# A change to a kernel

A Trainium2 kernel in raw Bass. Each change is traced through the code before it is run; then its result is given, and at the end why.

## The inputs

From the reference program:

~~~python
D_MODEL = 2048
BATCH = 1
SEQ = 256
DEPTH = 1
EPS = 1e-6
SSD_WIDTH = D_MODEL // 2
SSD_HEAD_DIM = 64
SSD_HEADS = SSD_WIDTH // SSD_HEAD_DIM
SSD_GROUPS = 2
SSD_STATE = 128
SSD_CONV = 4
SSD_CHUNK = 128
ATT_WIDTH = D_MODEL - SSD_WIDTH
ATT_HEAD_DIM = 128
ATT_HEADS = ATT_WIDTH // ATT_HEAD_DIM
ATT_KV_HEADS = 4
IDX_HEADS = 16
IDX_HEAD_DIM = 64
IDX_TOPK_MAX = 256
Q_BLOCK = 128
D_FF = 4 * D_MODEL
MIX_WIDTH = SSD_WIDTH + ATT_WIDTH
DT_COL_SCALE = 0.1
N_Z = SSD_WIDTH
N_BC = SSD_GROUPS * SSD_STATE
CONV_CH = SSD_WIDTH + 2 * N_BC
N_DT = SSD_HEADS
N_Q = ATT_HEADS * ATT_HEAD_DIM
N_KV = ATT_KV_HEADS * ATT_HEAD_DIM
N_QI = IDX_HEADS * IDX_HEAD_DIM
N_KI = IDX_HEAD_DIM
N_WI = IDX_HEADS
IN_SIZES = (N_Z, CONV_CH, N_DT, N_Q, N_KV, N_KV, N_QI, N_KI, N_WI)
IN_WIDTH = N_Z + CONV_CH + N_DT + N_Q + 2 * N_KV + N_QI + N_KI + N_WI
N_MIXERS = 4
FOX_HEADS = 16
FOX_HEAD_DIM = D_MODEL // FOX_HEADS
LRU_WIDTH = 2688
LRU_BLOCKS = 16
CONV_WIDTH = 4
LRU_C = 8.0
def setup_inputs(seed=0):
    out = dict(first_inputs(seed))
    for name, value in second_inputs(seed + 1).items():
        if name != "x":
            out[name + "_2"] = value
    return out
def setup_inputs(seed=0):
    import zlib
    import numpy as np
    out = dict(_drawn_inputs(seed))
    spreads = {}
    factors = {'conv_b': 6.945,
     'g_ssd': 12.521,
     'g_q': 8.0,
     'g_k': 8.0,
     'g_kidx': 4.6,
     'g_mlp': 3.274,
     'fox_b_f_2': 24.48,
     'norm_g_2': 8.0}
    for name, (base, spread) in spreads.items():
        noise = np.random.default_rng([zlib.crc32(name.encode()), seed]).standard_normal(out[name].shape)
        drawn = base * np.exp(spread * noise) if base else spread * noise
        out[name] = __import__('jax').numpy.asarray(drawn.astype(out[name].dtype))
    for name, factor in factors.items():
        out[name] = (out[name] * factor).astype(out[name].dtype)
    return out
~~~

## The kernel

This version passes the check below. Parts that the changes do not touch are left out, as marked.

~~~python
from contextlib import ExitStack
import concourse.bass as bass
from concourse import mybir
P = 128
TOK = 256
NT = TOK // P
D = 2048
KT = D // P
EPS = 1e-6
NEG = -1e30
SSD_W, HEADS_S, HD_S, GROUPS, STATE, TAPS = 1024, 16, 64, 2, 128, 4
HPG = HEADS_S // GROUPS
# ... lines 13 to 27 left out
HEADS_F = 16
F = 4 * D
HALF = F // 2
UP = HALF // 512
DOWN = D // 512
HT = HALF // P
# ... lines 34 to 38 left out
SLOTS = HALF // (2 * P)
UNITS = (3, 5, 6, 8, 9, 11, 12)
SUMMED = 2 * len(UNITS)
# ... lines 42 to 52 left out
def hybrid_then_fox(nc, x, g_mix, w_in, conv_w, conv_b, dt_bias, a_log, d_skip, g_ssd, g_q, g_k,
# ... lines 54 to 56 left out
    with ctx:
        def sem(name):
            return ctx.enter_context(nc.semaphore(name))
# ... lines 60 to 87 left out
        def combinations(start, at, which):
            end = start
            for i in which:
                end = summed_blocks(end, at, i)
            return end
        FEW, MORE = range(2), range(2, len(UNITS))
# ... lines 94 to 123 left out
                    [("Z", [P, NT, SSD_W], F32)])
        at = region(at, [("QI", [P, HEADS_I // 2, TOK], F32), ("R", [P, 2, 512], F32)],
                    [("QT", [P, HEADS_A, TOK], F32), ("KTt", [P, KV_A, TOK], F32)])
        at = region(at, [("KI2", [P, NT, 2 * HD_I], F32), ("KIT", [P, TOK], F32), ("SC", [P, 3 * P], F32),
                         ("WK", [P, TOK], F32), ("GT", [P, TOK], F32), ("EQ", [P, TOK], F32),
                         ("CS", [P, TOK], F32), ("M8", [P, 8], F32)],
                    [("Lm", [P, 4, 3 * P], F32), ("V", [P, NT, KV_A * HD], F32)])
        assert combinations(arena, "b", MORE) <= arena + 4 * NT * D
        at = region(arena, [("HB", [P, NT, D], F32)], [("FQ", [P, HEADS_F, TOK], F32)])
        low = region(at, [("hh", [P, HT, TOK], F32R), ("hl", [P, HT, TOK], F32R), ("RB", [P, 2, 512], F32)])
        combinations(low, "g", FEW)
        region(at, [("hh_hl", [P, 2 * HT, TOK], F32)])
        region(at, [("G1", [P, D], F32)])
        at = region(at, [("FK", [P, HEADS_F, TOK], F32)])
        region(at, [("NPf", [P, KT, 2 * HEADS_F], F32R), ("NRf", [P, KT, HEADS_F], F32)])
        low = region(at, [("FV", [P, NT, D], F32), ("PTf", [P, HEADS_F, 3 * P], F32)])
        region(low, [("Lf", [P, 2, 3 * P], F32),
                    ("FS", [P, 10, NT * HEADS_F], F32), ("FB", [P, HEADS_F], F32),
                    ("CT", [HEADS_F, TOK], F32),
                    ("BT", [P, 8, 3 * P], F32), ("Uf", [P, P], F32), ("ONE", [P, P], F32),
                    ("FST", [P, 16], F32), ("RCf", [P, TOK], F32)],
               [("FTT", [2 * HEADS_F, TOK], F32)])
        SM, VB, PR, PC, SQS, DTS, FMm, Um, Vm, MK = (T[n] for n in "SM VB PR PC SQS DTS FMm Um Vm MK".split())
        CB, BM, Y, XD, E, GS, XC, PTm, XDD, ST = (T[n] for n in "CB BM Y XD E GS XC PTm XDD ST".split())
        GR = T["GR"]
        U, Q, K, Z, QI, R, QT, KTt, KI2, KIT = (T[n] for n in "U Q K Z QI R QT KTt KI2 KIT".split())
        SC, WK, GT, EQ, CS, M8, Lm, V = (T[n] for n in "SC WK GT EQ CS M8 Lm V".split())
        HB, FQ, hh, hl, RB, FK, G1, FV, PTf = (T[n] for n in "HB FQ hh hl RB FK G1 FV PTf".split())
        Lf, FS, FB, CT, BT, Uf, ONE = (T[n] for n in "Lf FS FB CT BT Uf ONE".split())
        kept_x = nc.dram_tensor("kept_x", (TOK, D), F32).ap().rearrange("(t p) n -> p t n", p=P)
        kept_turned = nc.dram_tensor("kept_turned", (P, 2 * len(SPILLED), 2, TOK), F32).ap()
        sums = nc.dram_tensor("key_sums", (HEADS_F, TOK), F32).ap()
        FST, G = T["FST"], T["G"]
        narrow = {0: (T["NHm"], T["NRm"], T["NLm"]), 2: (T["NPf"][:, :, 0:HEADS_F], T["NRf"], T["NPf"][:, :, HEADS_F:])}
        NPf = T["NPf"]
        SMT, FTT = T["SMT"], T["FTT"]
        RCm, RCf = T["RCm"], T["RCf"]
        bank = [ctx.enter_context(nc.psum_tensor(f"bank{i}", [P, 512], F32)) for i in range(8)]
        acc = [[bank[0], bank[1]], [bank[2], bank[3]]]
        side = bank[4:8]
        raw_landed = [sem(f"raw_landed{i}") for i in range(4)]
# ... lines 165 to 170 stand in the diff
        x_landed = [sem(f"x_landed{i}") for i in range(8)]
        g_landed = sem("g_landed")
        narrow_landed = sem("narrow_landed")
        narrow_high = sem("narrow_high")
        narrow_low = sem("narrow_low")
        g1_landed = sem("g1_landed")
        vec_landed = sem("vec_landed")
        gs_landed = sem("gs_landed")
        fb_landed = sem("fb_landed")
        sums_stored = sem("sums_stored")
        bias_landed = sem("bias_landed")
        bias_ready = sem("bias_ready")
        x_kept = sem("x_kept")
        x_back = sem("x_back")
        turned_kept = sem("turned_kept")
        turned_back = [sem(f"turned_back{i}") for i in range(2)]
        comb_part = sem("comb_part")
        comb_sums = sem("comb_sums")
        comb_high = sem("comb_high")
        comb_low = sem("comb_low")
        mixed_right = sem("mixed_right")
        mixed_part = sem("mixed_part")
        mixed_sums = sem("mixed_sums")
        mixed_high = sem("mixed_high")
        mixed_low = sem("mixed_low")
        pair_part = sem("pair_part")
        pair_side = sem("pair_side")
        pair_early = sem("pair_early")
        consts_ready = sem("consts_ready")
        pool_order = sem("pool_order")
        dve_order = sem("dve_order")
        act_order = sem("act_order")
        sum_ready = sem("sum_ready")
        ssq_ready = sem("ssq_ready")
        var_ready = sem("var_ready")
        std_ready = sem("std_ready")
        gmix_landed = sem("gmix_landed")
        gains_ready = sem("gains_ready")
        piece_landed = [sem(f"piece_landed{k}") for k in range(KT)]
        piece_high = sem("piece_high")
        opening_low = sem("opening_low")
# ... lines 212 to 252 left out
        B_HALF = UP + 2 * DOWN
        def up_acc(half, n):
            return 2 * n - (1 if half == 0 and n else 0)
        O_DOWN = [up_acc(half, UP) for half in range(2)]
# ... lines 257 to 265 left out
        wide_chunks = ({B_FOX + n for n, (kind, _) in enumerate(FOX) if n and kind in TFORM}
                       | {b0 + half * B_HALF + n for b0 in (B_M1, B_M2) for half in range(2) for n in range(UP)}
                       - narrow_chunks)
        PHASES = {b: (1, 1) for b in narrow_chunks}
        PHASES.update((b, (3, 0)) for b in wide_chunks)
        for b0 in (B_M1, B_M2):
            for half in range(2):
                first = b0 + half * B_HALF + (half == 0)
                lead, rest = ((3, 2), (3, 0)) if half else ((1, 3), (1, 0))
                PHASES.update((b, rest) for b in wide_chunks if first <= b < first + UP)
                PHASES[first, 0] = lead
# ... lines 277 to 328 left out
        def summed_unit(m, half, i):
            return SUMMED * (m // 3) + half * len(UNITS) + i
        def mixed_unit(m, half, c, i):
            return MIXED * (m // 3) + (2 * half + c) * len(UNITS) + i
# ... lines 333 to 336 left out
        def combos(m, i):
            at = "g" if i in FEW else "bx"[m // 3]
            cs, ch, cl = (T[f"{n}{at}{i}"] for n in ("CS", "CH", "CL"))
            tile = 2 * UNITS[i]
# ... lines 341 to 345 left out
        def left(tile, k):
            return P if k == 0 and tile // 2 in UNITS else TOK
        def after_slot(b, s):
            return 4 * b + s + 1
# ... lines 350 to 370 left out
            ins.then_inc(side_free[uses[name][0]], 1)
        def bc(ap, n):
            return ap.unsqueeze(2).broadcast_to([P, ap.shape[1], n])
        def heads(ap, n):
            return ap.rearrange("p (h d) -> p h d", d=n)
        def ctr(k):
            return (slice(0, P), slice(P, 3 * P))[k]
        @block.sync
        def _(sp):
            def chunk(w, b, j, k0, col):
                if not (isinstance(b, int) and b == 0):
                    sp.wait_ge(chunk_used, 4 * b + j - 3)
                src = w[k0 * P:(k0 + 4) * P, col].rearrange("(k p) n -> p k n", p=P)
                sp.dma_start(slot(raw, b, j), src).then_inc(raw_landed[j], 16)
            def panel(w, b, k0, col):
                for j in range(4):
                    chunk(w, b, j, k0 + 4 * j, slice(col, col + 512))
            def turned_part(i):
                k0, k1 = SPILLED[i]
                return XHL[:, k0:k1, :, :].bitcast(F32), kept_turned[:, 2 * i:2 * i + 2, :, :]
            def turned_store(i):
                here, there = turned_part(i)
                sp.dma_start(there, here).then_inc(turned_kept, 16)
            def turned_load(m, i):
                if i == 0:
                    sp.wait_ge(turned_kept, 96 * (m // 3 + 1))
                here, there = turned_part(i)
                sp.dma_start(here, there).then_inc(turned_back[i // 3], 16)
            def half_panels(w, b, col, kept={}, after={}):
                for j in range(4):
                    sp.wait_ge(chunk_used, 4 * b + j - 3)
                    c, r = col + 256 * (j // 2), 8 * P * (j % 2)
                    sp.dma_start(slot(raw, b, j).rearrange("p a (c n) -> p (a c) n", n=256),
                                 w[r:r + 8 * P, c:c + 256].rearrange("(k p) n -> p k n", p=P))\
                      .then_inc(raw_landed[j], 16)
                    if j in kept:
                        at = (slice(0, P), kept[j] // 2, slice(1024 * (kept[j] % 2), 1024 * (kept[j] % 2) + 1024))
                        sp.wait_ge(sum_ready, 12)
                        sp.dma_start(kept_x[at], X[at]).then_inc(x_kept, 16)
                    if j in after:
                        after[j]()
# ... lines 412 to 417 stand in the diff
                    b = b0 + half * B_HALF
# ... lines 419 to 425 stand in the diff
                        if half == 0 and n >= 2:
                            turned_store(n - 2)
                    for c in range(2):
                        for i in range(SLOTS):
                            bi, j = b + UP + 4 * c + i // 4, i % 4
                            sp.wait_ge(chunk_used, 4 * bi + j - 3)
                            r = half * HALF + 2 * P * i
                            sp.dma_start(slot(raw, bi, j).rearrange("p (k c) n -> p k (c n)", k=2),
# ... lines 434 to 446 stand in the diff
            def x_part(i, c0, width):
                cols = slice(c0, c0 + width)
                sp.dma_start(X[:, :, cols], x[0].rearrange("(t p) n -> p t n", p=P)[:, :, cols])\
                  .then_inc(x_landed[i], 16)
            x_part(0, 0, 256)
            for k in range(KT):
                sp.dma_start(slot(raw, B_WIN, k // 4)[:, k % 4, :], w_in[0][k * P:(k + 1) * P, C_QI:C_QI + 512])\
                  .then_inc(piece_landed[k], 16)
                if k % 2 == 0 and k < KT - 2:
                    x_part(k // 2 + 1, 128 * k + 256, 256)
            for n in range(1, len(WIN)):
                for j in range(4):
                    chunk(w_in[0], B_WIN + n, j, 4 * j, slice(WIN[n][1], WIN[n][1] + 512))
                    if n == 1 and j == 2:
                        narrow_weights(w_in[0], narrow[0][1], C_KI, W_KW, 0)
                        narrow_weights(w_in[0], narrow[0][1], C_DT, HEADS_S, W_KW)
            for n in range(DOWN):
                panel(w_out[0], B_WOUT + n, 0, 512 * n)
            mlp(w_up[0], w_down[0], B_M1)
            for n, (kind, col) in enumerate(FOX):
                if kind in TFORM and n:
                    half_panels(fox_w_in[0], B_FOX + n, col)
                else:
                    panel(fox_w_in[0], B_FOX + n, 0, col)
                if n == 0:
                    narrow_weights(fox_w_in[0], narrow[2][1], 3 * D, HEADS_F, 0)
            for n in range(DOWN):
                panel(fox_w_out[0], B_FOUT + n, 0, 512 * n)
                if n == 0:
                    sp.dma_start(G1[:, :], norm_g[0, 1].unsqueeze(0).broadcast_to([P, D])).then_inc(g1_landed, 16)
            mlp(mlp_w1[0], mlp_w2[0], B_M2, norm_g[0, 3])
            for t in range(NT):
                for q in range(4):
                    cols = slice(512 * q, 512 * q + 512)
                    sp.wait_ge(x_final, 4 * t + q + 1)
                    sp.dma_start(out[0, t * P:(t + 1) * P, cols], X[:, t, cols]).then_inc(out_stored, 16)
            sp.wait_ge(out_stored, 128)
        def landed(b, j):
            return 16 * b
        def split(b, j):
            return 4 * b + j - 3
        @block.gpsimd
        def _(pool):
            def causal(t):
                pool.memset(t[:, :], 0.0).then_inc(pool_order, 1)
            def causal_select(t):
                for c in (0, 2 * P):
                    last = pool.affine_select(out=t[:, c:c + P], in_=t[:, c:c + P], compare_op=ALU.is_ge,
                                              fill=NEG, base=0, pattern=[[-1, P]], channel_multiplier=1)
                return last
# ... lines 497 to 520 left out
            pool.wait_ge(chunk_used, 4 * B_FOX)
# ... lines 522 to 547 left out
        def _(act):
# ... lines 549 to 559 left out
            def take_quarter(m, q):
                if m == 1:
                    act.wait_ge(chunk_used, 4 * (B_WOUT + DOWN - 1) + q + 1)
# ... lines 563 to 590 left out
            def square_sums(which, q, src):
                act.wait_ge(ssq_ready, 4 * which + q + 1)
                after(act.activation(junk[:, :], src[0], ACT.Square, accum_out=ssq[:, 0, q:q + 1]))
                act.activation(junk[:, :], src[1], ACT.Square, accum_out=ssq[:, 1, q:q + 1]).then_inc(ssq_ready, 1)
            def squares(which, q):
                if which == 2:
                    act.wait_ge(chunk_used, 4 * (B_FOUT + q) + 4)
                    square_sums(which, q, [acc[(O_FOUT + q) % 2][t][:, :] for t in range(NT)])
                else:
                    act.wait_ge(sum_ready, 4 * (which - which // 3) + q + 1)
                    src = HB if which == 4 else X
                    square_sums(which, q, [src[:, t, 512 * q:512 * q + 512] for t in range(NT)])
# ... lines 603 to 612 left out
            def take(kind, o, n, b):
                if kind in ("xbc", "fq", "fk"):
                    return
                act.wait_ge(chunk_used, 4 * b + 4)
# ... lines 617 to 634 left out
            def mlp(b0, o0, u0, which):
                m = 3 if which == 4 else 1
                def pair_slot(b, half, c, s):
                    if s in UNITS:
                        i = UNITS.index(s)
                        n = mixed_unit(m, half, c, i)
# ... lines 641 to 646 left out
                def whole(u, o, b):
                    act.wait_ge(chunk_used, 4 * b + 4)
# ... lines 649 to 651 left out
                def part(u, o, b, j):
                    act.wait_ge(chunk_used, 4 * b + j + 1)
# ... lines 654 to 664 left out
                def hidden(j, half, n, b):
                    if j >= 2:
                        if half == 0 and n == 0:
                            return
                        u, e, wide, tile = up_acc(half, n), 1, False, 4 * n
                    else:
                        n, b = n - 1, b - 1
                        if n < 0:
                            return
                        u, e, wide, tile = up_acc(half, n + 1) - 1, 3, half == 0 and n == 0, 4 * n + 2
                        if wide:
                            tile = 4 * n
                    o, u = o0 + half * O_HALF + u, u0 + half * U_HALF[0] + u
                    if j % 2:
                        high(u, half, tile, wide)
                        if tile // 2 - 1 in UNITS:
                            i = UNITS.index(tile // 2 - 1)
                            act.wait_ge(comb_sums, summed_unit(m, half, i) + 1)
                            for cs, ch, _ in combos(m, i):
                                ins = act.activation(ch, cs, ACT.Copy)
                            ins.then_inc(comb_high, 1)
                    elif wide:
                        whole(u, o, b)
                    else:
                        part(u, o, b, e)
                for half in range(2):
                    b = b0 + half * B_HALF
                    if half:
                        act.wait_ge(pair_part, parts(m, 0, 1) + 5)
                    for n in range(UP):
                        for j in range(4):
                            if n or j >= (2 if half else 3 if which == 1 else 4):
                                hi(b + n, j)
                            if which == 4 and half == 0 and (n, j) in ((1, 2), (2, 0), (2, 2), (3, 0)):
                                squares(3, (2 * n + j // 2) - 3)
                            hidden(j, half, n, b + n)
                    od = o0 + half * O_HALF + O_DOWN[half]
                    for c in range(2):
                        bp = b + UP + 4 * c
                        for s in range(SLOTS):
                            pair_slot(bp, half, c, s)
# ... lines 706 to 712 stand in the diff
                                    act.activation(RB[:, 0, :], acc[od % 2][0][:, :], ACT.Copy)\
                                       .then_inc(acc_freed[od % 2][0], 1)
                            if half and c and s in (2, 4):
                                squares(which, s // 2 - 1)
                            if half and c and which == 1 and s == 15:
                                take_quarter(2, 0)
                                take_quarter(2, 1)
                    if half == 0:
                        hi(b + UP + 8, 0)
                        hi(b + UP + 8, 1)
            def piece(k):
                act.wait_ge(piece_landed[k], 16)
                h, w = (slot(z, B_WIN, k // 4)[:, k % 4, :] for z in (wh, raw))
                act.activation(h, w, ACT.Copy).then_inc(piece_high, 1)
            def first_squares(q):
                act.wait_ge(x_landed[2 * q], 16)
                act.wait_ge(x_landed[2 * q + 1], 16)
                for t in range(NT):
                    ins = act.activation(junk[:, :], X[:, t, 512 * q:512 * q + 512], ACT.Square,
                                         accum_out=ssq[:, t, q:q + 1])
                    if t < NT - 1 or q < 3:
                        after(ins)
                if q == 3:
                    ins.then_inc(ssq_ready, 1)
            act.dma_start(GR[:, :], g_mix[0].rearrange("(k p) -> k p", p=P)).then_inc(gmix_landed, 16)
            wait_full(act, "gmix")
            free(act.activation(gT[:, 0:KT], side_bank("gmix")[:, 0:KT], ACT.Copy), "gmix")
            wait_emptied(act, "gmix")
            for n in range(8):
                if n == 0:
                    piece(0)
                take_pair(0, n)
                if n:
                    piece(2 * n)
                piece(2 * n + 1)
                if n in (2, 4):
                    first_squares(n // 2 - 1)
            hi(B_WIN + 1, 0)
            first_squares(2)
            first_squares(3)
            def dt_logs(T, asked, told):
# ... lines 754 to 882 left out
            def fox_part(n, j):
                acc_o = fox_acc(n) + j // 2
                act.wait_ge(chunk_used, 4 * (B_FOX + n) + j + 1)
# ... lines 886 to 919 left out
            def fox_high(n):
                act.wait_ge(chunk_used, 4 * (B_FOUT - 1) + n // 2 + 1)
# ... lines 922 to 987 left out
            for t in range(NT):
                if t == 0:
                    act.wait_ge(norm_tokens, 1)
                else:
                    act.wait_ge(chunk_used, 4 * (B_FOUT + DOWN))
# ... lines 993 to 1018 left out
        def _(dve):
# ... lines 1020 to 1101 left out
            def add_panel(o, b, q, dst, scale=None, first=False):
                dve.wait_ge(chunk_used, 4 * b + 4)
                cols = slice(512 * q, 512 * q + 512)
                for t in range(NT):
                    src = acc[o % 2][t][:, :]
                    if first:
# ... lines 1108 to 1114 left out
            def take(kind, o, n, b):
                dve.wait_ge(chunk_used, 4 * b + 4)
# ... lines 1117 to 1172 left out
            def mlp(b0, o0, u0, dst, m):
# ... lines 1174 to 1198 left out
                def hidden(j, half, n):
# ... lines 1200 to 1207 left out
                        u, wide = up_acc(half, n + 1) - 1, half == 0 and n == 0
                        tile = 4 * n if wide else 4 * n + 2
                    o, u = o0 + half * O_HALF + u, u0 + half * U_HALF[0] + u
                    mixed = tile // 2 - 1 in UNITS
                    if j % 2:
                        low(u, half, tile, wide)
                        if mixed:
                            combos_low(half, UNITS.index(tile // 2 - 1))
                    else:
                        if mixed:
                            i = UNITS.index(tile // 2 - 1)
                            combos_sums(half, i, u - 1)
                            dve.wait_ge(comb_sums, summed_unit(m, half, i) + 1)
                        square(u, o, wide)
                def combos_sums(half, i, u):
                    s0, s1, s2, s3 = (combo(m, i, q)[0] for q in range(4))
                    a11, a21, a12, a22 = (RB[:, k, t * P:(t + 1) * P] for k in range(2) for t in range(2))
                    n = summed_unit(m, half, i)
                    if m == 3 and i >= 2:
                        dve.wait_ge(x_kept, 64)
                        dve.wait_ge(ssq_ready, 17)
                    if half:
                        dve.wait_ge(chunk_used, 4 * (b0 + B_HALF))
                    dve.wait_ge(sq_ready, 2 * u + 2)
                    dve.tensor_tensor(s0, a22, a21, ALU.subtract).then_inc(comb_part, 1)
                    dve.tensor_tensor(s2, a21, a11, ALU.subtract)
                    dve.wait_ge(comb_part, 2 * n + 1)
                    dve.tensor_tensor(s1, a11, s0, ALU.add).then_inc(comb_part, 1)
                    dve.wait_ge(comb_part, 2 * n + 2)
                    dve.tensor_tensor(s3, a12, s1, ALU.subtract).then_inc(comb_sums, 1)
                def combos_low(half, i):
                    dve.wait_ge(comb_high, summed_unit(m, half, i) + 1)
                    for cs, ch, cl in combos(m, i):
                        ins = dve.tensor_tensor(cl, cs, ch.bitcast(F32), ALU.subtract)
                    ins.then_inc(comb_low, 1)
                def pair_slot(b, half, c, s):
                    j = s % 4
                    if s not in UNITS:
                        lo(b + s // 4, j)
                        return
                    i = UNITS.index(s)
# ... lines 1249 to 1255 stand in the diff
                    dve.tensor_tensor(w[1], w[1], w[3], ALU.add).then_inc(mixed_right, 1)
                    dve.wait_ge(mixed_right, n + 1)
                    dve.tensor_tensor(t1, w[0], w[1], ALU.add).then_inc(mixed_part, 1)
                    dve.wait_ge(mixed_part, n + 1)
                    dve.tensor_tensor(t0, t1, w[3], ALU.subtract)
                    dve.tensor_tensor(t2, t1, w[2], ALU.add).then_inc(mixed_sums, 1)
                    dve.wait_ge(mixed_sums, n + 1)
                    lo(b + s // 4, j)
                    dve.wait_ge(mixed_high, n + 1)
                    at = i % 2
                    dve.tensor_tensor(TL[at][:, :, :], TS[at][:, :, :], TH[at][:, :, :].bitcast(F32), ALU.subtract)\
                       .then_inc(mixed_low, 1)
                def add(t, c, src, first=False):
                    d = dst[:, t, 512 * c:512 * c + 512]
                    if first:
                        return dve.tensor_scalar(d, src, scale[:, t:t + 1], None, ALU.mult)
                    return dve.scalar_tensor_tensor(out=d, in0=src, scalar=scale[:, t:t + 1], in1=d,
                                                    op0=ALU.mult, op1=ALU.add)
                def products(b, half, c, o):
                    r0, r1 = RB[:, 0, :], RB[:, 1, :]
                    first = m == 3 and half == 0
                    if c:
                        q6, q7, p5 = side[1], side[2], side[3]
                        freed = [(pair_side, 8 * (m // 3) + 4 * half + i + 1) for i in range(4)]
# ... lines 1280 to 1286 stand in the diff
                    add(0, c, r0, first).then_inc(pair_part, 1)
                    dve.wait_ge(*freed[1])
                    dve.wait_ge(pair_part, n + 1)
                    dve.tensor_tensor(r0, r1, p5[:, :], ALU.subtract).then_inc(pair_part, 1)
                    dve.wait_ge(pair_part, n + 2)
                    add(0, c + 1, r0, first).then_inc(pair_part, 1)
                    dve.tensor_tensor(r1, r1, q7[:, :], ALU.add).then_inc(freed[2][0], 1)
                    dve.wait_ge(*freed[2])
                    dve.wait_ge(pair_part, n + 3)
                    dve.tensor_tensor(r0, r1, p5[:, :], ALU.subtract).then_inc(freed[3][0], 1)
                    dve.wait_ge(*freed[3])
                    add(1, c + 1, r0, first).then_inc(pair_part, 1)
                def direct(b, half):
                    n = parts(m, half, 0)
                    dve.wait_ge(chunk_used, 4 * (b + 4))
                    dve.wait_ge(pair_part, n + 4)
                    dve.tensor_tensor(RB[:, 0, :], side[2][:, :], RB[:, 1, :], ALU.subtract).then_inc(pair_part, 1)
                    add(0, 0, side[0][:, :])
                    add(0, 1, side[1][:, :])
                    add(1, 1, side[3][:, :])
                    dve.wait_ge(pair_part, n + 5)
                    add(1, 0, RB[:, 0, :], m == 3 and half == 0).then_inc(pair_part, 1)
                    dve.wait_ge(pair_part, n + 6)
                    if half:
                        for q in range(2):
                            dve.engine_nop().then_inc(sum_ready, 1)
                def direct_first(o, half):
                    dve.wait_ge(pair_early, 2 * (m // 3) + half + 1)
                    dve.wait_ge(pair_part, parts(m, half, 1) + 4)
                    dve.tensor_tensor(RB[:, 0, :], acc[o % 2][1][:, :], RB[:, 1, :], ALU.subtract)\
                       .then_inc(acc_freed[o % 2][1], 1)
                    add(0, 2, acc[o % 2][0][:, :]).then_inc(acc_freed[o % 2][0], 1)
                def direct_last(o, half):
                    dve.wait_ge(acc_freed[o % 2][1], o // 2 + 1)
                    add(1, 2, RB[:, 0, :], m == 3).then_inc(pair_part, 1)
                    dve.wait_ge(pair_part, parts(m, half, 1) + 5)
                def direct_second(b, o):
                    dve.wait_ge(chunk_used, 4 * (b + 4))
                    for t in range(NT):
                        add(t, 3, acc[(o + 1) % 2][t][:, :]).then_inc(acc_freed[(o + 1) % 2][t], 1)
                for half in range(2):
                    b, od = b0 + half * B_HALF, o0 + half * O_HALF + O_DOWN[half]
                    for n in range(UP):
# ... lines 1330 to 1333 left out
                    for c in range(2):
                        bp = b + UP + 4 * c
                        for s in range(SLOTS):
                            pair_slot(bp, half, c, s)
                            if c == 0 and s < 2:
                                hidden(s, half, UP)
                            if half == 0 and c == 0 and m == 3 and s == 7:
                                inverse_square(3, 17)
                            if c and s == 1:
                                direct(b + UP, half)
                            if s == UNITS[-1] + 2:
                                products(bp, half, c, od)
# ... lines 1346 to 1350 left out
                    if half == 0:
                        lo(b + UP + 8, 0)
                        direct_first(od + 2, 0)
                        lo(b + UP + 8, 1)
                        direct_second(b + UP + 4, od + 2)
# ... lines 1356 to 1767 left out
            def last_sums(o, add):
                mine = [rstd[:, 5, t:t + 1] for t in range(NT)]
                def summed_up(t, c):
                    if t == NT - 1 and c:
                        dve.wait_ge(chunk_used, 4 * B_END)
# ... lines 1773 to 1864 left out
        def _(pe):
# ... lines 1866 to 1870 left out
            def rows(b, j, o_par, first, last, k0, h=XH, l=XL, tokens=range(NT), used=chunk_used):
                pe.wait_ge(lo_ready, split(b, j))
                for kk in range(4):
                    for t in tokens:
# ... lines 1875 to 1877 left out
                        pe.matmul(o, sh, mh, start=first and kk == 0, stop=False)
                        pe.matmul(o, sh, ml, start=False, stop=False)
                        mm = pe.matmul(o, sl, mh, start=False, stop=last and kk == 3)
                if used is not None:
                    mm.then_inc(used, 1)
            def cols(b, j, o_par, first, last, k0):
                pe.wait_ge(lo_ready, split(b, j))
                for kk in range(4):
                    mm = k_tile(b, j, kk, o_par, first and kk == 0, last and kk == 3, k0 + kk)
                mm.then_inc(chunk_used, 1)
            def half_cols(b, o, back=0):
                for j in range(4):
# ... lines 1890 to 1905 left out
                    mm.then_inc(chunk_used, 1)
                    yield j
            def k_tile(b, j, kk, o_par, first, last, k):
                for f in range(4):
# ... lines 1910 to 1912 left out
                    pe.matmul(o, sh, mh, start=first and f % 2 == 0, stop=False, skip_group_check=True)
                    pe.matmul(o, sh, ml, start=False, stop=False, skip_group_check=True)
                    mm = pe.matmul(o, sl, mh, start=False, stop=last, skip_group_check=True)
# ... lines 1916 to 1922 left out
            def opening_panel():
# ... lines 1924 to 1928 left out
                for k in range(KT):
# ... lines 1930 to 1935 left out
                    if k % 4 == 3:
                        mm.then_inc(chunk_used, 1)
# ... lines 1938 to 1973 left out
            def normed_panel(m, b, o):
# ... lines 1975 to 1984 left out
                for k in range(KT):
# ... lines 1986 to 1992 left out
                    if k % 4 == 3:
                        mm.then_inc(chunk_used, 1)
                    if k == 1:
                        pe.wait_ge(sum_ready, 4 * (m - 1) + 2)
                        for n in (2, 3):
                            turn_token(m, n, 1)
                    elif k % 4 == 1 and k < 12:
                        turn_quarter(m, k // 4 + 1)
            def panel(form, b, o, plan={}, slot=0):
                acc_wait(o)
                for j in range(4):
                    if form is cols:
                        cols(b, j, o % 2, j == 0, j == 3, 4 * j)
                    else:
                        rows(b, j, o % 2, j == 0, j == 3, 4 * j)
                    side_work(plan, slot + j)
            def three(bk, a, w, first=False, last=False):
                pe.matmul(bk[:, :], a[0], w[0], start=first, stop=False)
                pe.matmul(bk[:, :], a[0], w[1], start=False, stop=False)
                return pe.matmul(bk[:, :], a[1], w[0], start=False, stop=last)
            def eight(b, s, banks, early=None):
                j = s % 4
                pe.wait_ge(lo_ready, split(b + s // 4, j))
                order = [(k, t, c) for k in range(2) for t in range(NT) for c in range(2)]
                if early is not None:
                    order.sort(key=lambda at: at[2])
                for n, (k, t, c) in enumerate(order):
                    a = [z[:, 2 * s + k, t * P:(t + 1) * P] for z in (hh, hl)]
                    mm = three(banks[2 * t + c], a, [slot(z, b + s // 4, j)[:, 2 * k + c, :] for z in (wh, wl)],
                               s == 0 and k == 0, s == SLOTS - 1 and k == 1)
                    if early is not None and n == 3:
                        mm.then_inc(early, 1)
                mm.then_inc(chunk_used, 1)
            def seven(m, b, half, c, s, banks, sums):
                j, i = s % 4, UNITS.index(s)
                n, first, last = summed_unit(m, half, i), i == 0, s == UNITS[-1]
                w11, w_right, w21, w22 = ([slot(z, b + s // 4, j)[:, q, :] for z in (wh, wl)] for q in range(4))
                t1, t2, t4 = ([th, tl] for _, th, tl in mixes(i))
                s1, s2, s3, s4 = (combo(m, i, q)[1:] for q in range(4))
                a11, a12 = ([z[:, 2 * s + k, 0:P] for z in (hh, hl)] for k in range(2))
                a22 = [z[:, 2 * s + 1, P:2 * P] for z in (hh, hl)]
                p1, q6, q7, p5 = sums
                pe.wait_ge(lo_ready, split(b + s // 4, j))
                three(p1, a11, w11, first, last)
# ... lines 2037 to 2047 stand in the diff
                    for n in range(UP):
                        if half == 0 and n == 0 and m == 3:
                            normed_panel(m, b, o)
                        elif half == 0 and n == 0:
                            first_panel(cols, m, b, o)
                        else:
                            for j in half_cols(b + n, o + up_acc(half, n),
                                               48 * (m // 3 + 1) if half and n == 0 else 0):
                                pass
                    od = o + O_DOWN[half]
                    for c in range(2):
                        bp = b + UP + 4 * c
                        sums = [acc[od % 2][0], acc[od % 2][1], acc[(od + 1) % 2][0], acc[(od + 1) % 2][1]]
                        banks = side
                        if c:
                            sums, banks = side, [acc[(od + 2 + i % 2) % 2][i // 2] for i in range(4)]
                        for s in range(SLOTS):
                            if c == 0:
                                pe.wait_ge(hl_ready, 2 * (u + (s if half else up_acc(half, s // 2 + 1))) + 2)
                            if s == 0 and half:
                                pe.wait_ge(pair_part, parts(m, 0, 1) + 4)
                            if s == (0 if c else UNITS[0]):
                                acc_wait(od + 2 * c)
                                acc_wait(od + 2 * c + 1)
                            if c and s == UNITS[0]:
                                pe.wait_ge(pair_part, parts(m, 0, 0) + 6)
                            if s in UNITS:
                                seven(m, bp, half, c, s, banks, sums)
                            elif not (half and c and s >= SLOTS - 2):
                                eight(bp, s, banks, pair_early if c and s == SLOTS - 1 else None)
                            if half and c and m == 1 and s == 13:
                                pe.wait_ge(pair_side, 8)
                                turn_quarter(2, 0)
                last_slots(m, bp, banks)
            def last_slots(m, b, banks):
                def blocks(s, t, c):
                    for k in range(2):
                        a = [z[:, 2 * s + k, t * P:(t + 1) * P] for z in (hh, hl)]
                        mm = three(banks[2 * t + c], a, [slot(z, b + s // 4, s % 4)[:, 2 * k + c, :] for z in (wh, wl)],
                                   False, s == SLOTS - 1 and k == 1)
                    return mm
                for n, (s1, c1) in enumerate([(s, c) for c in range(2) for s in (SLOTS - 2, SLOTS - 1)] if m == 1 else []):
# ... lines 2090 to 2093 left out
                    if c1:
                        mm.then_inc(chunk_used, 1)
# ... lines 2096 to 2099 left out
                for t, c in [(t, c) for t in range(NT) for c in range(2)] if m == 3 else []:
                    for s in (SLOTS - 2, SLOTS - 1):
# ... lines 2102 to 2104 left out
                        if t and c:
                            mm.then_inc(chunk_used, 1)
# ... lines 2107 to 2146 left out
            def fill(name):
# ... lines 2148 to 2256 left out
                else:
                    pe.wait_ge(step["lf_ready"], 1)
                    pe.wait_ge(consts_ready, 4)
                    first, second = FS[:, 7, 0:HEADS_F], FS[:, 7, HEADS_F:]
                    pe.matmul(bk[0:HEADS_F, 0:P], first, Uf[:, :], start=True, stop=True)
                    pe.matmul(bk[0:HEADS_F, P:TOK], first, ONE[:, :], start=True, stop=False)
# ... lines 2263 to 2308 left out
            for t in range(NT):
                for j in (2, 3):
# ... lines 2311 to 2314 left out
                    rows(B_FOUT + n, j, (O_FOUT + n) % 2, False, j == 3, 4 * j, tokens=[t],
                         used=chunk_used if t else norm_tokens if j == 3 else None)
# ... lines 2317 to 2334 left out
~~~

## The check

Each version is built for the chip and then run in the instruction-level simulator with its race detector on. The run must end, and the outputs must be finite and agree with the reference within bounds. A version can fail by a data race, a semaphore race, a deadlock, NaN or inf, wrong values, a read of memory that it has not written, or a refusal by the build. The simulator fills memory that was never written with NaN and refuses most reads of bytes that still belong to an earlier tile. The race detector takes semaphore waits and drains, with what follows from them, as order. Queue order serves between TensorE's matmuls and transposes, except in the row-tile case below; on another engine it does not order a compute instruction's write after an earlier compute instruction's read, whatever the distance. It also counts as data races, when nothing orders them, two engines on one PSUM bank and 32-partition quadrant, reads included; two matmuls from different row tiles of one tiling mode into one bank and quadrant; and two Pool instructions in which different Q7 cores both read or both write the same 16 partitions, the cores being counted from each operand's start partition. A wait on an engine's compute instruction covers its earlier compute instructions. Most reads of SBUF or PSUM bytes last written under another tensor's name are refused, padding included.

## Change 1, to the kernel above

~~~diff
--- before.py
+++ after.py
@@ -165,6 +165,7 @@
         hi_ready = sem("hi_ready")
         lo_ready = sem("lo_ready")
         chunk_used = sem("chunk_used")
+        unit_done = sem("unit_done")
         acc_freed = [[sem(f"acc_freed{p}{b}") for b in range(2)] for p in range(2)]
         side_full = [sem(f"side_full{i}") for i in range(4)]
         side_free = [sem(f"side_free{i}") for i in range(4)]
@@ -412,6 +413,10 @@
             def narrow_weights(w, dst, col, width, n0):
                 sp.dma_start(dst[:, :, n0:n0 + width], w[:, col:col + width].rearrange("(k p) n -> p k n", p=P))\
                   .then_inc(narrow_landed, 16)
+            def kept_back(m):
+                sp.wait_ge(unit_done, mixed_unit(m, 0, 2, 0))
+                for q in range(3, 6):
+                    turned_load(m, q)
             def mlp(w_a, w_b, b0, last_gain=None):
                 m = 3 if last_gain is not None else 1
                 for half in range(2):
@@ -419,7 +424,7 @@
                     if half == 0:
                         panel(w_a, b, 0, half * HALF)
                     else:
-                        half_panels(w_a, b, half * HALF, after={0: lambda: [turned_load(m, q) for q in range(3, 6)]})
+                        half_panels(w_a, b, half * HALF, after={0: lambda: kept_back(m)})
                     for n in range(1, UP):
                         kept = {1: {1: 0, 3: 1}, 2: {1: 2, 3: 3}} if half == 0 and last_gain is not None else {}
                         half_panels(w_a, b + n, half * HALF + 512 * n, kept.get(n, {}))
@@ -434,13 +439,14 @@
                                          w_b[r:r + 2 * P, PAIR * c:PAIR * c + PAIR].rearrange("(k p) n -> p k n", p=P))\
                               .then_inc(raw_landed[j], 16)
                             if half == 0 and c and i == 15:
+                                sp.wait_ge(unit_done, mixed_unit(m, 0, 1, len(UNITS) - 1))
                                 for q in range(3):
                                     turned_load(m, q)
                             if half and c and last_gain is not None and i == 1:
                                 sp.dma_start(G[:, :], last_gain.unsqueeze(0).broadcast_to([P, D])).then_inc(g_landed, 16)
                     if half and last_gain is not None:
                         sp.wait_ge(x_kept, 64)
-                        sp.wait_ge(chunk_used, after_slot(b + UP + 4, UNITS[-1]))
+                        sp.wait_ge(unit_done, mixed_unit(m, half, 1, len(UNITS)))
                         for i in range(4):
                             at = (slice(0, P), i // 2, slice(1024 * (i % 2), 1024 * (i % 2) + 1024))
                             sp.dma_start(X[at], kept_x[at]).then_inc(x_back, 16)
@@ -706,7 +712,7 @@
                             if c == 0 and s < 2:
                                 hidden(s, half, UP, b + UP)
                             if s == UNITS[-1] + 2:
-                                act.wait_ge(chunk_used, after_slot(bp, UNITS[-1]))
+                                act.wait_ge(unit_done, mixed_unit(which, half, c, len(UNITS)))
                                 if c:
                                     act.activation(RB[:, 0, :], side[0][:, :], ACT.Copy).then_inc(pair_side, 1)
                                 else:
@@ -1249,7 +1255,10 @@
                     n = mixed_unit(m, half, c, i)
                     w = [slot(raw, b + s // 4, j)[:, q, :] for q in range(4)]
                     dve.wait_ge(raw_landed[j], landed(b + s // 4, j))
-                    dve.wait_ge(chunk_used, after_slot(b, UNITS[i - 2]) if i >= 2 else 4 * b)
+                    if i >= 2:
+                        dve.wait_ge(unit_done, n - 1)
+                    else:
+                        dve.wait_ge(chunk_used, 4 * b)
                     if half == 0 and c == 0 and i == 0:
                         dve.wait_ge(turned_kept, 96 * (m // 3 + 1))
                     (t0, _, _), (t1, _, _), (t2, _, _) = mixes(i)
@@ -1280,7 +1289,7 @@
                     else:
                         q6, q7, p5 = acc[o % 2][1], acc[(o + 1) % 2][0], acc[(o + 1) % 2][1]
                         freed = [(acc_freed[(o + i // 2) % 2][i % 2], (o + i // 2) // 2 + 1) for i in range(4)]
-                    dve.wait_ge(chunk_used, after_slot(b, UNITS[-1]))
+                    dve.wait_ge(unit_done, mixed_unit(m, half, c, len(UNITS)))
                     n, c = parts(m, half, c), 2 * c
                     dve.wait_ge(*freed[0])
                     dve.tensor_tensor(r1, q6[:, :], r0, ALU.subtract).then_inc(freed[1][0], 1)
@@ -2037,11 +2046,11 @@
                 three(banks[0], a12, w21)
                 pe.wait_ge(comb_low, n + 1)
                 three(banks[1], s4, w22)
-                three(q7, s3, w_right, first, last)
+                three(q7, s3, w_right, first, last).then_inc(chunk_used, 1)
                 pe.wait_ge(mixed_low, mixed_unit(m, half, c, i) + 1)
                 three(p5, s1, t1, first, last)
                 three(q6, s2, t2, first, last)
-                three(banks[2], a22, t4).then_inc(chunk_used, 1)
+                three(banks[2], a22, t4).then_inc(unit_done, 1)
             def mlp(m, b0, o0, u0):
                 for half in range(2):
                     b, o, u = b0 + half * B_HALF, o0 + half * O_HALF, u0 + half * U_HALF[0]
~~~

### Trace

1. Hunks in order.
- `unit_done = sem("unit_done")`: one new semaphore.
- `kept_back(m)` on SP: waits `unit_done` at `mixed_unit(m, 0, 2, 0)`, then issues turned loads 3 to 5 into `XHL`.
- `half_panels(... after={0: ...})`: calls `kept_back(m)`.
- At `i == 15`, half 0, c=1: a new SP wait before turned loads 0 to 2.
- Reload of `X` from `kept_x`: its `chunk_used` wait becomes a `unit_done` wait.
- ACT at s=14, `RB` copy: same replacement.
- DVE `pair_slot`: for i>=2 the wait becomes `unit_done, n - 1`; `chunk_used, 4 * b` stays for i<2.
- DVE `products`: same replacement, threshold `mixed_unit(m, half, c, len(UNITS))`.
- PE `seven`: `chunk_used` moves up to the q7 product; `unit_done` rises on the last product.

2. Counting. `seven` runs once per unit: 7 units for each (half, c), 28 per MLP, 56 in all. `mixed_unit` is `MIXED * (m // 3) + (2 * half + c) * 7 + i`. The value of `MIXED` is on a line left out, but the kept lines `mixed_right`, `mixed_sums` and `mixed_low` rise once per unit and wait for that index plus 1, so the second MLP's counting needs 28. `unit_done` also rises once per unit, so "units 0..k finished" is `unit_done >= k+1`. Counts agree.

3. Does any read of the weight slot follow the early `chunk_used`? The products are p1 with `w11`, banks[0] with `w21`, banks[1] with `w22` and q7 with `w_right`. The last three, `three(p5, s1, t1...)`, `three(q6, s2, t2...)` and `three(banks[2], a22, t4)`, take combos, hidden tiles and mixed tiles. None names `wh` or `wl`. The Trainium skill's TensorE page has matmuls complete in program order, so the increment covers all four weight products.

4. Can SP overwrite `raw` while DVE still reads it for t0, t1, t2? SP's reload waits `chunk_used, 4 * bi + j - 3`, the count that includes the same slot j of the previous round. PE reaches that increment only after `pe.wait_ge(lo_ready, split(...))`. On DVE, `lo(b + s // 4, j)` comes after `dve.wait_ge(mixed_sums, n + 1)`, whose increment sits on the t2 instruction, after t1 and t0. All raw reads therefore precede `lo_ready`. What follows on DVE, the `TL` subtraction, reads `TS` and `TH` only. The body of `lo` is not printed, but PE's need for `wl` ties its completion to `lo_ready`. Closed.

5. Mixed tiles, which PE now reads after `chunk_used`. They are double-buffered by `at = i % 2`. At i=2 (s=6), half 0, c=0, m=1: n=2, DVE waits `unit_done >= 1`, so unit 0 is done. At i=4 (s=9): n=4, waits 3, so units 0 to 2 are done, including unit 2 of the same parity. At i=6 (s=12): waits 5, covering unit 4. For c=1, i=2: n=9, waits 8, covering unit 7. The threshold is exact. For i<2, `chunk_used >= 4 * b` with b the pair's first chunk: in c=1 it includes slot 15 of c=0, an `eight` issued after unit 12; in c=0 it includes the up panel. By TensorE completion order all earlier units are finished. ACT's writes of `TH` are on omitted lines; DVE's `mixed_sums` follows the new wait, and nothing printed shows ACT bypassing it.

6. Combos and hidden tiles: `s1`, `s2`, `a22` are also read after the early increment. Half 1's `combos_sums` waits `chunk_used, 4 * (b0 + B_HALF)`, all half-0 chunks, with slot 15 following slot 12. `hidden` in half 1 writes `hh` only after a half-1 up chunk (`part` waits `chunk_used, 4 * b + j + 1`), again later than unit 12 of half 0. For m=3 the combos with i>=2 lie at "x", and `X` is reloaded after `unit_done >= 28 + 3*7 + 7 = 56`, the very last unit. Closed by that wait.

7. Turned loads. Before loads 0 to 2, SP's slot-15 weight wait is `4*bi`, meaning slots 0 to 11 of c=1: six units. The new threshold is `mixed_unit(m,0,1,6)` = 13 for m=1, units 0 to 12, i.e. 7 + 6. Before loads 3 to 5, half 1's j=0 wait is `4*b - 3`, ending at slot 12, the seventh unit; new threshold 14. So each restores exactly the unit-level guarantee that the moved increment weakened. For m=3 the values are 41 and 42.

8. Could these SP waits hang? At 13, unit 12 in count (slot 11, c=1) needs raw slots up to 11; SP has already issued slot 15. At 14, slot 12 is needed, long issued. At 56 the last unit's weights are issued as well. Unit n needs `mixed_low` n+1, which DVE gives after waiting only for unit n-2. No ring: PE finishes n-2 before DVE is asked to prepare n. `turned_kept` is waited for by load 0 as before.

9. PSUM readers. ACT at s=14 reads `side[0]` or the acc p1 bank after `mixed_unit(which, half, c, 7)`. Here `which` replaces m: `m = 3 if which == 4 else 1`, and the code tests `which == 1`; 4//3 = 1 and 1//3 = 0, so the result matches. DVE `products` evaluates its threshold before `n, c = parts(m, half, c), 2 * c`, so c is still 0 or 1. For half 1, c=1, m=1 it is 28, the last unit. All seven p1, q6, q7 and p5 groups end at UNITS[-1], so the reads follow the last write.

10. Readers still on `chunk_used`: `direct` waits `4 * (b + 4)`, slot 15; `direct_second` likewise; `direct_first` uses `pair_early`, placed on slot 15's fourth product. All follow unit 12. The `G` load in c=1 at i=1 sits behind count `4*bi - 2`, slot 13 of c=0, past unit 12. Pool's wait and those of the FOX readers start at the full MLP end; in `last_slots` the m=1 `chunk_used` increments come after slots 14 and 15 products, later still.

11. Is any order lost on DVE by replacing its `chunk_used` wait for i>=2? `wl` reuse at slot j needs PE to be done with slot s-4. SP's reload itself waited that `chunk_used`, and DVE waits `raw_landed[j]`, so the order arrives through the DMA. `raw_landed` cannot be met by a later load early, because the next load on j needs the later `lo_ready`.

12. Semaphore soundness: `unit_done` is raised only by PE, one per unit in order, never cleared in printed code, so each threshold is met by one determined increment. Total semaphore count cannot be formed from the printed lists; the change adds one. `three` returns the matmul, so both `then_inc` calls are legal, with one increment each.

13. Weighing: no printed reader is left relying on the early `chunk_used` for mixed tiles, combos or sums. The riskiest new access is DVE's rewrite of a mixed tile while PE still reads it for p5, q6 and banks[2]; `dve.wait_ge(unit_done, n - 1)` closes it, with the SP waits closing the `XHL` reload. The remaining risk is in omitted lines. The forecast is a pass.

Verdict before the run: it passes the check (chance of passing: 88 in 100).

### Result

The version passed the check. It also gave the right result on a Trainium2 chip.

## Why change 1 passed

A near version failed with a data race:

~~~text
RaceCondition: Single-core race (core 0)
WRITE(XHL_72) without proper synchronization with prior op READ(TH1_65) which is PE instruction #3973, but this WRITE is only synchronized with PE instructions through #3970. The current op is SDMA packets on HWDGE queue of SP (qSPDynamicHW) engines 0,1,2,3,4,5,6,7,8,9,10,11,12,13,14,15 (#152 on engine 0).
Prior Instruction I-11937 :  PE Matmult out=[dt.float32@bank7_set:[[512, 128], [1, 512]]] in=[dt.float32r@TH1_65_set:[[1536, 128], [1, 512]], dt.float32r@CLb5_131_set:[[384, 128], [1, 128]]] start_tensor_calc=False stop_tensor_calc=False tile_size=(128, 128) tile_position=(0, 0) 
[cut]
~~~

From that version to this one:

~~~diff
--- before.py
+++ after.py
@@ -414,4 +414,8 @@
                 sp.dma_start(dst[:, :, n0:n0 + width], w[:, col:col + width].rearrange("(k p) n -> p k n", p=P))\
                   .then_inc(narrow_landed, 16)
+            def kept_back(m):
+                sp.wait_ge(unit_done, mixed_unit(m, 0, 2, 0))
+                for q in range(3, 6):
+                    turned_load(m, q)
             def mlp(w_a, w_b, b0, last_gain=None):
                 m = 3 if last_gain is not None else 1
@@ -421,5 +425,5 @@
                         panel(w_a, b, 0, half * HALF)
                     else:
-                        half_panels(w_a, b, half * HALF, after={0: lambda: [turned_load(m, q) for q in range(3, 6)]})
+                        half_panels(w_a, b, half * HALF, after={0: lambda: kept_back(m)})
                     for n in range(1, UP):
                         kept = {1: {1: 0, 3: 1}, 2: {1: 2, 3: 3}} if half == 0 and last_gain is not None else {}
@@ -436,4 +440,5 @@
                               .then_inc(raw_landed[j], 16)
                             if half == 0 and c and i == 15:
+                                sp.wait_ge(unit_done, mixed_unit(m, 0, 1, len(UNITS) - 1))
                                 for q in range(3):
                                     turned_load(m, q)
~~~

The early increment, `three(q7, s3, w_right, first, last).then_inc(chunk_used, 1)`, leaves three products after it: p5, q6 and `banks[2]`. They read mixed tiles, combos and `hh`/`hl`, not the weight slot, so the slot may be refilled. Anything that overwrites the mixed tiles needs an order with those products, and the slot's own `chunk_used` count no longer gives it.

The most exposed place is the turned loads on SP, which write `XHL`; by the message its bytes overlap `TH1`. In the near version their only order against PE came from the `chunk_used` waits of the weight slots before them. Its message names a DMA write of `XHL_72` against a PE read of `TH1_65` into `bank7`, moving operand `TH1`, stationary operand `CLb5`. The write is ordered only through PE #3970 and the read is #3973: three matmuls later, within the products behind the moved increment. `CLb5` points to unit index 5, whose parity `i % 2` is 1, matching `TH1`.

Here `sp.wait_ge(unit_done, mixed_unit(m, 0, 1, len(UNITS) - 1))` and, in `kept_back`, `sp.wait_ge(unit_done, mixed_unit(m, 0, 2, 0))` precede the loads. `unit_done` rises on the unit's last product, and the skill's TensorE page has matmuls complete in program order. The deciding rule, that a wait covers an engine's instructions only through the incrementing one, is seen in the message.

The trace in hindsight. Step 7 decided it: thresholds 13 and 14 for `m == 1`, 41 and 42 for `m == 3`, each covering the last unit that the slot wait used to cover. Recounted, 13 covers `UNITS[5]`, slot 11, the unit index in the near message.

No step that decides the verdict is false. Step 8 is too broad in saying that DVE waits only for unit n-2: for `i < 2` it waits for `chunk_used` at `4 * b`, as step 5 has it, and that count too is reached before unit n. Steps 2, 6, 7 and 8 take `MIXED` as 28 although its line is left out; step 4 rests on the unprinted body of `lo`, and step 5 on unprinted `TH` writes by ACT. The pass settles these for the simulator, and the run on the chip gave the right result.

To carry over. When a completion increment is moved ahead of an engine's last reads, list every wait on that semaphore, including DMA writes whose only order came from an unrelated slot wait, and check that each rewriter of the buffers read late is ordered after those reads, by a wait on the later increment or on a count that the engine reaches only after them.
